# A change to a kernel

A Trainium2 kernel in raw Bass. Each change is traced through the code before it is run; then its result is given, and at the end why.

## The inputs

From the reference program:

~~~python
D_MODEL = 1024
BATCH = 1
SEQ = 512
DEPTH = 1
DEC_BATCH = 8
DEC_SEQ = 8
PAST_LEN = 512
PAGE_SIZE = 128
DA_HEADS = 8
DA_DK = 64
DA_DV = 2 * DA_DK
DA_QK_W = DA_HEADS * 2 * DA_DK
DA_V_W = DA_HEADS * DA_DV
Q_BLOCK = 128
CHUNK = 128
SG_GROUPS = 8
SG_WIDTH = 1024
SG_GDIM = SG_WIDTH // SG_GROUPS
N_MEM = 256
MX_HEADS = 4
MX_DH = 256
MX_W = MX_HEADS * MX_DH
N_BUCKETS = 32
MAX_DISTANCE = 128
N_BRANCH = 3
BR_IN = DA_V_W + SG_WIDTH + MX_W
IN_W = 2 * DA_QK_W + DA_V_W + 2 * SG_WIDTH + MX_W + N_BRANCH * D_MODEL
D_FF = -(-8 * D_MODEL // (3 * 256)) * 256
RMS_EPS = 1e-6
NEG_INF = -1e30
kernel_name = "gated_parallel_diffattn_chunkgmlp_memxattn_step"
_drawn_inputs = setup_inputs
def setup_inputs(seed: int = 0) -> dict:
    key = jax.random.key(seed)
    ks = jax.random.split(key, 32)
    n_pages = PAST_LEN // PAGE_SIZE
    used = DEC_BATCH * n_pages
    n_pool = used + (-(-used // 4))
    f32 = jnp.float32
    def nrm(k, shape, scale=1.0):
        return jax.random.normal(k, shape, f32) * scale
    page_table = jax.random.permutation(ks[7], n_pool)[:used].reshape(DEC_BATCH, n_pages).astype(jnp.int32)
    return {
        "x_prompt": nrm(ks[0], (BATCH, SEQ, D_MODEL)),
        "x_sample": nrm(ks[1], (DEC_BATCH, DEC_SEQ, D_MODEL)),
        "mem_prompt": nrm(ks[2], (BATCH, N_MEM, D_MODEL)),
        "cache_da_k": nrm(ks[3], (DEPTH, n_pool, PAGE_SIZE, DA_HEADS, 2 * DA_DK)),
        "cache_da_v": nrm(ks[4], (DEPTH, n_pool, PAGE_SIZE, DA_HEADS, DA_DV)),
        "cache_mem_k": nrm(ks[5], (DEPTH, DEC_BATCH, N_MEM, MX_HEADS, MX_DH)),
        "cache_mem_v": nrm(ks[6], (DEPTH, DEC_BATCH, N_MEM, MX_HEADS, MX_DH)),
        "page_table": page_table,
        "g_attn": 1.0 + nrm(ks[8], (DEPTH, D_MODEL), 0.05),
        "w_in": nrm(ks[9], (DEPTH, D_MODEL, IN_W), D_MODEL ** -0.5),
        "da_lam": nrm(ks[10], (DEPTH, 4, DA_DK), 0.1),
        "da_subln": 1.0 + nrm(ks[11], (DEPTH, DA_DV), 0.05),
        "rel_bias": nrm(ks[12], (N_BUCKETS, DA_HEADS), 0.5),
        "sg_norm": 1.0 + nrm(ks[13], (DEPTH, SG_WIDTH), 0.05),
        "sg_w": nrm(ks[14], (DEPTH, SG_GROUPS, CHUNK, CHUNK), CHUNK ** -0.5),
        "sg_b": 1.0 + nrm(ks[15], (DEPTH, SG_GROUPS, CHUNK), 0.1),
        "g_mem": 1.0 + nrm(ks[16], (DEPTH, D_MODEL), 0.05),
        "w_mem_kv": nrm(ks[17], (DEPTH, D_MODEL, 2 * MX_W), D_MODEL ** -0.5),
        "w_branch": nrm(ks[18], (DEPTH, BR_IN, D_MODEL), (BR_IN // N_BRANCH) ** -0.5),
        "w_out": nrm(ks[19], (DEPTH, D_MODEL, D_MODEL), D_MODEL ** -0.5),
        "g_ffn": 1.0 + nrm(ks[20], (DEPTH, D_MODEL), 0.05),
        "w_up": nrm(ks[21], (DEPTH, D_MODEL, 2 * D_FF), D_MODEL ** -0.5),
        "w_down": nrm(ks[22], (DEPTH, D_FF, D_MODEL), D_FF ** -0.5),
        "g_final": 1.0 + nrm(ks[23], (D_MODEL,), 0.05),
    }
def setup_inputs(seed=0):
    import zlib
    import numpy as np
    out = dict(_drawn_inputs(seed))
    spreads = {}
    factors = {}
    for name, (base, spread) in spreads.items():
        noise = np.random.default_rng([zlib.crc32(name.encode()), seed]).standard_normal(out[name].shape)
        drawn = base * np.exp(spread * noise) if base else spread * noise
        out[name] = __import__('jax').numpy.asarray(drawn.astype(out[name].dtype))
    for name, factor in factors.items():
        out[name] = (out[name] * factor).astype(out[name].dtype)
    return out
~~~

## The kernel

This version passes the check below. Parts that the changes do not touch are left out, as marked.

~~~python
from contextlib import ExitStack
import concourse.bass as bass
from concourse import mybir
F32 = mybir.dt.float32
F32R = mybir.dt.float32r
I32 = mybir.dt.int32
ALU = mybir.AluOpType
ACT = mybir.ActivationFunctionType
AX = mybir.AxisListType
P = 128
D = 1024
KT = D // P
SEQ = 512
NB, TS = 8, 8
NS = NB * TS
# ... lines 16 to 18 left out
PAST, PAGE = 512, 128
PAGES = PAST // PAGE
KEYS = PAST + TS
# ... lines 22 to 44 left out
def decoder_layer(nc, xT, memT, w_stream, page_table, cache_k, cache_v, mem_k, mem_v, consts,
                  bias_select, params, sg_norm, sg_bias, sg_wT,
                  yT, kT_out, v_out, vs_out, mkT_out, mv_out, vn_out):
    ctx = ExitStack()
    with ctx:
        base = (nc.sbuf_base + 63) // 64 * 64
        top = nc.sbuf_usable_end
        class Region:
            def __init__(self, at):
                self.at = at
            def take(self, name, shape, dtype=F32):
                size = 4
                for n in shape[1:]:
                    size *= n
                t = nc.alloc_sbuf_tensor_at(name, shape, dtype, offset=self.at)
                self.at += (size + 31) // 32 * 32
                assert self.at <= top, (name, self.at, top)
                return t
        whole = Region(base)
        w_raw = whole.take("w_raw", [P, 2, D])
        w_hi = whole.take("w_hi", [P, 2, D], F32R)
        w_lo = whole.take("w_lo", [P, 2, D], F32R)
# ... lines 67 to 69 left out
        pages = whole.take("pages", [1, NB * PAGES], I32)
        lam_w = whole.take("lam_w", [1, 2 * DK + 8])
        diag_at = whole.at
        diag = whole.take("diag", [P, 5, P])
        x_sb = whole.take("x_sb", [P, KT, T])
        h_at = whole.at
        h_hi = whole.take("h_hi", [P, KT, T], F32R)
        h_lo = whole.take("h_lo", [P, KT, T], F32R)
        o_at = whole.at
        o_hi = whole.take("o_hi", [P, KT, T], F32R)
        o_lo = whole.take("o_lo", [P, KT, T], F32R)
        merged_at = whole.at
        merged = whole.take("merged", [P, KT, T])
        z_at = whole.at
        tail = Region(top - 4 * 6 * T - 64)
        tail.at = tail.at // 32 * 32
        tail_at = tail.at
# ... lines 87 to 91 left out
        da = Region(merged_at)
# ... lines 93 to 96 left out
        aT_s = da.take("aT_s", [P, (PAGES + 1) * 64])
        b_sel = Region(da.at).take("b_sel", [BUCKETS + 1, REV])
        masked_s = da.take("masked_s", [64, D])
        o_s = da.take("o_s", [64, 2, DV])
        assert da.at <= z_at
        da = Region(z_at)
        qT = da.take("qT", [P, KT, T])
        kT = da.take("kT", [P, KT, T])
        v_nat = da.take("v_nat", [P, QT + 1, D])
        assert da.at <= tail_at, (da.at, tail_at)
        v_new = Region(tail_at).take("v_new", [P, D])
        turn = scaled
        da = Region(o_at)
# ... lines 110 to 115 stand in the diff
        logit_p = da.take("logit_p", [P, 2, 2, SEQ])
        a_p = da.take("a_p", [P, 2, SEQ])
        aT_p = da.take("aT_p", [P, 2, SEQ])
        o_p = da.take("o_p", [P, 2, SEQ])
        assert da.at <= merged_at
        sg = Region(z_at)
        s_nat = sg.take("s_nat", [P, QT + 1, D])
        s_slot = sg.take("s_slot", [P, 2, QT + 1, P])
        uT = sg.take("uT", [P, KT, T])
        norm_b = sg.take("norm_b", [P, D])
        sgb_b = sg.take("sgb_b", [P, GROUPS, P])
        sg_w = sg.take("sg_w", [P, GROUPS, P])
        sg_ws = Region(diag_at).take("sg_ws", [NS, GROUPS, NS])
        mixed = scaled[:, 0, :]
        assert sg.at <= tail_at, (sg.at, tail_at)
        mx = Region(z_at)
        zmT = mx.take("zmT", [P, KT, T])
        kmT = mx.take("kmT", [P, KT, MEM])
        m_x = Region(mx.at).take("m_x", [P, KT, MEM])
        vm_nat = mx.take("vm_nat", [P, MT, D])
        mx2 = Region(mx.at)
        m_hi = mx.take("m_hi", [P, KT, MEM], F32R)
        m_lo = mx.take("m_lo", [P, KT, MEM], F32R)
        assert mx.at <= tail_at, (mx.at, tail_at)
# ... lines 140 to 144 left out
        mx3 = Region(mx2.at)
        p_m = mx2.take("p_m", [P, QT, MEM])
        pT_m = mx2.take("pT_m", [P, MT, SEQ])
        masked_m = mx3.take("masked_m", [32, D])
        o_m = mx3.take("o_m", [32, 2, MXD])
        assert mx2.at <= tail_at
        mx2 = Region(o_at)
        km_pg = mx2.take("km_pg", [P, 2, KT, MEM])
        vm_pg = mx2.take("vm_pg", [P, 2, MT, D])
        wo = Region(z_at)
        m2_hi = wo.take("m2_hi", [P, KT, T], F32R)
        m2_lo = wo.take("m2_lo", [P, KT, T], F32R)
        assert wo.at <= tail_at
        ff = Region(o_at)
        g_hi = ff.take("g_hi", [P, FT, T], F32R)
        g_lo = ff.take("g_lo", [P, FT, T], F32R)
        assert ff.at <= tail_at, (ff.at, tail_at)
        y_sb = Region(h_at).take("y_sb", [P, KT, T])
# ... lines 163 to 180 left out
        def sem(name):
            return ctx.enter_context(nc.semaphore(name))
# ... lines 183 to 221 left out
        y_ready = sem("y_ready")
        turned = sem("turned")
        nat_done = sem("nat_done")
        o_hi_done = sem("o_hi_done")
        o_lo_done = sem("o_lo_done")
        merged_done = sem("merged_done")
        ffn_hi = sem("ffn_hi")
        ffn_lo = sem("ffn_lo")
        stored = sem("stored")
        vs_stored = sem("vs_stored")
# ... lines 232 to 237 stand in the diff
        s_neg = sem("s_neg")
        s_exp = sem("s_exp")
        s_rc = sem("s_rc")
        s_coef = sem("s_coef")
        s_comb = sem("s_comb")
        s_aT = sem("s_aT")
        s_pv = sem("s_pv")
        s_masked = sem("s_masked")
        s_osum = sem("s_osum")
        s_oss = sem("s_oss")
# ... lines 248 to 251 left out
        s_oout = sem("s_oout")
        p_bias = sems("p_bias")
        p_q = sem("p_q")
# ... lines 255 to 309 left out
        bias_sd = nc.dram_tensor("bias_sd", [HEADS, 2, TS, KEYS], F32, kind="Internal").ap()
        bias_pd = nc.dram_tensor("bias_pd", [HEADS, P, SEQ], F32, kind="Internal").ap()
        def wait(eng, s, value):
            if not isinstance(value, int) or value > 0:
                eng.wait_ge(s, value)
        def settle(eng, i):
            if not isinstance(i, int):
                eng.sem_inc(waits_passed, 1)
# ... lines 318 to 332 left out
        def _(sp):
            def load_w(p, u):
                wait(sp, w_lo_done, p - 1)
                sp.dma_start(w_raw[:, u, :], w_stream[bass.ds(p, 1)].rearrange("a p n -> (a p) n"))\
                    .then_inc(w_loaded[u], 16)
            def stream(start, end):
                with sp.Fori(start // 2, end // 2) as i:
                    for u in range(2):
                        load_w(2 * i + u, u)
            def page_of(b):
                return [sp.value_load(pages[0:1, bass.ds(b * PAGES + j, 1)], min_val=0,
                                      max_val=cache_k.shape[0] - 1) for j in range(PAGES)]
            def key_pages(b, at):
                wait(sp, s_scores, b)
                for j in range(PAGES):
# ... lines 348 to 370 stand in the diff
            sp.dma_start(cst[:, :], consts).then_inc(cst_loaded, 16)
            sp.dma_start(par[:, :], params).then_inc(cst_loaded, 16)
            sp.dma_start(b_sel[:, :], bias_select).then_inc(cst_loaded, 16)
            for u in range(2):
                load_w(u, u)
            sp.dma_start(pages[:, :], page_table).then_inc(cst_loaded, 16)
            sp.wait_ge(line_ready, 2)
            sp.dma_start(line_d, rel_line[:, :]).then_inc(line_stored, 16)
            sp.wait_ge(line_stored, 16)
            for c in range(2):
                sp.dma_start(bias_sd[:, c], bass.AP(tensor=line_d.tensor, offset=TS - 1,
                                                    ap=[[REV, HEADS], [-1, TS], [1, KEYS]]))\
                    .then_inc(bias_skewed, 16)
            sp.dma_start(bias_pd, bass.AP(tensor=line_d.tensor, offset=KEYS - 1 - (SEQ - P),
                                          ap=[[REV, HEADS], [-1, P], [1, SEQ]])).then_inc(bias_skewed, 16)
            stream(2, FIRST["k"])
            sp.wait_ge(bias_skewed, 48)
            sp.wait_ge(cst_loaded, 64)
            sp.dma_start(bias_s[:, :], bias_sd.rearrange("h c t k -> (h c t) k")).then_inc(bias_s_loaded, 16)
            stream(FIRST["k"], FIRST["v"])
            at = page_of(0)
            key_pages(0, at)
            value_pages(0, at)
            stream(FIRST["v"], FIRST["da_branch"] + 2)
            sp.wait_ge(v_zero, 1)
            load_new_values(0)
            load_keys(1)
# ... lines 398 to 408 stand in the diff
            peeled(sp, HEADS // 2, load_bias)
            stream(FIRST["da_branch"] + 2, FIRST["s"])
            sp.wait_ge(o_lo_done, KT)
            sp.wait_ge(stored, 32)
            sp.dma_start(norm_b[:, :], bass.AP(tensor=sg_norm.tensor, offset=0, ap=[[0, P], [1, D]])).then_inc(sg_loaded, 16)
            sp.dma_start(sgb_b[:, :, :], bass.AP(tensor=sg_bias.tensor, offset=0, ap=[[0, P], [P, GROUPS], [1, P]])).then_inc(sg_loaded, 16)
            sp.dma_start(sg_w[:, :, :], sg_wT).then_inc(sg_loaded, 16)
            sp.wait_ge(g_zero, 1)
            for b in range(NB):
                sp.dma_start(sg_ws[b * TS:(b + 1) * TS, :, b * TS:(b + 1) * TS], sg_wT[0:TS, :, 0:TS],
# ... lines 419 to 424 left out
            def load_mem(i):
                for e in range(2):
                    b = 2 * i + e
                    wait(sp, m_scores, b - 1)
                    sp.dma_start(km_pg[:, e], mem_k[bass.ds(b, 1)].rearrange("a p (f m) -> (a p) f m", f=KT))\
                        .then_inc(km_loaded[e], 16)
                    wait(sp, m_pv, b - 1)
                    sp.dma_start(vm_pg[:, e], mem_v[bass.ds(b, 1)].rearrange("a (m p) n -> (a p) m n", p=P))\
# ... lines 433 to 445 left out
        def _(act):
            def split_hi(p, u):
                act.wait_ge(w_loaded[u], 16 * (p // 2 + 1) if isinstance(p, int) else 8 * (p - u) + 16)
# ... lines 449 to 489 left out
            for stage, dst, scale in (("q", qT, DK ** -0.5), ("k", kT, 1.0)):
                with act.Fori(0, 4) as i:
                    for u in range(2):
                        p = FIRST[stage] + 2 * i + u
                        evacuate(p, u, halves(dst[:, bass.ds(2 * i + u, 1), :].rearrange("p a n -> p (a n)")),
# ... lines 495 to 505 left out
            def s_output(b):
                act.wait_ge(s_oT, b + 1)
                nc.scalar.activation(qT[:, :, bass.ds(SEQ + b * TS, TS)],
                                     bank(6)[:, 0:64].rearrange("p (h t) -> p h t", h=HEADS), ACT.Copy,
                                     scale=col(N_SUBG)).then_inc(s_oout, 1)
# ... lines 511 to 514 left out
            def s_body(i):
                for e in range(2):
                    b = 2 * i + e
                    if not isinstance(b, int) or b >= 3:
                        s_output(b - 3)
                    act.wait_ge(s_neg, b + 1)
                    nc.scalar.activation(logit_s[:, e, :], logit_s[:, e, :], ACT.Exp, bias=col(S_NEG),
                                         accum_out=col(S_SUM)).then_inc(s_exp, 1)
                    if not isinstance(b, int) or b >= 2:
                        s_square(b - 2)
            peeled(act, NB // 2, s_body, 2)
            s_output(NB - 3)
# ... lines 527 to 533 stand in the diff
                    m, w = n % 2, (n % 4 + 1) * P
                    act.wait_ge(p_neg, 8 * hp + n + 1)
                    for c in range(2):
                        last = nc.scalar.activation(logit_p[:, m, c, 0:w], logit_p[:, m, c, 0:w], ACT.Exp,
                                                    bias=col(P_NEG + 2 * m + c), accum_out=col(P_SUM + 2 * m + c))
                    last.then_inc(p_exp, 1)
                def turned_probs(n):
                    hp = hp0
                    m, w = n % 2, (n % 4 + 1) * P
                    act.wait_ge(p_turn, 8 * hp + n + 1)
                    wait(act, p_pv, 8 * hp + n - 1)
                    nc.scalar.activation(aT_p[:, m, 0:w], bank(2 + m)[:, 0:w], ACT.Copy).then_inc(p_aT, 1)
                def squares(e, hp):
                    act.wait_ge(p_pv, 8 * hp + 4 * e + 4)
                    for i in range(QT):
                        last = nc.scalar.activation(rms_b[:, i * DV:(i + 1) * DV], bank(e)[:, i * DV:(i + 1) * DV], ACT.Square,
                                                    accum_out=col(P_SS + 4 * e + i))
                    last.then_inc(p_oss, 1)
                def output(e, hp):
                    act.wait_ge(p_oT, 2 * hp + e + 1)
                    nc.scalar.activation(qT[:, bass.ds(2 * hp + e, 1), 0:SEQ].rearrange("p a n -> p (a n)"),
                                         bank(e), ACT.Copy, scale=col(N_SUBG)).then_inc(p_oout, 1)
# ... lines 556 to 574 stand in the diff
            def branch(stage):
                def body(i):
                    p = FIRST[stage] + 2 * i
                    act.wait_ge(acc_free[1], FIRST[stage] // 2 + i)
                    evacuate(p, 0, halves(gate[:, :]), ACT.Sigmoid)
                    split_hi(p + 2, 0)
                    act.wait_ge(mm_done, p + 2)
                    split_hi(p + 3, 1)
                with act.Fori(0, KT) as i:
                    body(i)
# ... lines 585 to 589 left out
            for j in range(QT + 1):
                rows = P if j < QT else NS
                place = s_slot[:, :, :, :].rearrange("p a j d -> p (a j d)") if j == QT else \
                    uT[:, :, :].rearrange("p k n -> p (k n)")[:, j * D:(j + 1) * D]
                last = nc.scalar.activation(place[0:rows, 0:D], s_nat[0:rows, j, :], ACT.Square, accum_out=col(G_SS + j, rows))
            last.then_inc(g_ss, 1)
            act.wait_ge(g_ss, 1)
            with act.Fori(0, 4) as i:
                for u in range(2):
                    p = FIRST["u"] + 2 * i + u
                    evacuate(p, u, halves(uT[:, bass.ds(2 * i + u, 1), :].rearrange("p a n -> p (a n)")),
# ... lines 601 to 610 left out
            def zm_body(i):
                for u in range(2):
                    p = FIRST["zm"] + 2 * i + u
                    evacuate(p, u, halves(zmT[:, bass.ds(2 * i + u, 1), :].rearrange("p a n -> p (a n)")),
# ... lines 615 to 622 left out
            with act.Fori(0, 4) as i:
                for u in range(2):
                    p = FIRST["mk"] + 2 * i + u
                    evacuate(p, u, kmT[:, bass.ds(2 * i + u, 1), :].rearrange("p a n -> p (a n)"), n=1)
                    split_hi(p + 2, u)
            turning("mv", 2 * KT, n=1)
            def m_output(b):
                act.wait_ge(m_oT, b + 1)
                out = zmT[:, :, bass.ds(SEQ + b * TS, TS)].rearrange("p (h f) t -> p f h t", f=2)
# ... lines 632 to 635 left out
            def m_body(i):
                for e in range(2):
# ... lines 638 to 641 left out
                    if not isinstance(i, int):
# ... lines 643 to 649 left out
            def c_output(h):
                act.wait_ge(c_pv, h + 1)
                for f in range(2):
                    last = nc.scalar.activation(zmT[:, bass.ds(2 * h + f, 1), 0:SEQ].rearrange("p a n -> p (a n)"),
                                                bank(f), ACT.Copy)
                last.then_inc(c_oout, 1)
            def c_body(h):
# ... lines 657 to 662 left out
                if not isinstance(h, int):
# ... lines 664 to 677 left out
            def resid_square(n, count):
                wait(act, summed, n + 2 * KT)
                nc.scalar.activation(square[:, :], x_sb[:, bass.ds(n - count, 1), :].rearrange("p a n -> p (a n)"),
# ... lines 681 to 690 left out
            with act.Fori(0, FT) as i:
# ... lines 692 to 698 left out
                nc.scalar.activation(g_hi[:, bass.ds(i, 1), :].rearrange("p a n -> p (a n)"), scaled[:, 0, :],
                                     ACT.Copy).then_inc(ffn_hi, 1)
            def down_body(i):
                for f in range(2):
                    for c in range(3):
                        q = 3 * f + c
                        p = FIRST["down"] + 6 * i + q
                        if isinstance(i, int) and p + 2 >= PANELS:
# ... lines 707 to 716 left out
        def _(dve):
# ... lines 718 to 768 left out
            def turning(stage, nat, count, sampled=True):
                with dve.Fori(0, 4) as i:
                    for u in range(2):
# ... lines 772 to 775 left out
                        last = nc.vector.tensor_copy(nat[:, 0:nt, bass.ds(n * P, P)],
                                                     bank(4 + u)[:, 0:nt * P].rearrange("p (j d) -> p j d", j=nt))
                        if sampled:
                            last = nc.vector.tensor_copy(nat[0:NS, QT, bass.ds(n * P, P)], bank(6 + u)[0:NS, 0:P])
# ... lines 780 to 783 left out
            def s_heads(b):
                dve.wait_ge(s_pv, b + 1)
                nc.vector.tensor_tensor(masked_s[:, :].rearrange("p (h d) -> p h d", h=HEADS),
                                        ps4[0:64, 0:2, :].rearrange("p a (h d) -> p (a h) d", d=DV),
                                        cst[0:64, C_M8:C_M8 + 8].unsqueeze(2).to_broadcast([64, HEADS, DV]),
                                        ALU.mult).then_inc(s_masked, 1)
                dve.wait_ge(s_masked, b + 1)
                nc.vector.tensor_reduce(o_s[:, 0, :], masked_s[:, :].rearrange("p (h d) -> p d h", h=HEADS),
                                        AX.X, ALU.add).then_inc(s_osum, 1)
            def s_norm(b):
                dve.wait_ge(s_orms, b + 1)
                wait(dve, s_oT, b)
                nc.vector.tensor_scalar(o_s[:, 1, :], o_s[:, 0, :], col(S_R, 64), None, ALU.mult)\
                    .then_inc(s_onorm, 1)
            def s_combined(b):
                dve.wait_ge(s_comb, b + 1)
                wait(dve, s_pv, b)
                nc.vector.tensor_copy(aT_s[:, 0:PAGES * 64], bank(2)[:, 0:PAGES * 64])
                nc.vector.tensor_copy(aT_s[0:TS, PAGES * 64:], bank(3)[0:TS, 0:64]).then_inc(s_aT, 1)
            def s_body(i):
                for e in range(2):
                    b = 2 * i + e
                    dve.wait_ge(s_scores, b + 1)
                    wait(dve, s_comb, b - 1)
                    settle(dve, b)
# ... lines 809 to 815 left out
                    if not isinstance(b, int) or b >= 2:
                        s_heads(b - 2)
                    if not isinstance(b, int) or b >= 1:
# ... lines 819 to 821 left out
                    dve.wait_ge(s_rc, b + 1)
                    nc.vector.tensor_scalar(coef_s[:, :], cst[:, C_COMB:C_COMB + 64], col(S_RC), col(N_LAMS),
                                            ALU.mult, ALU.mult).then_inc(s_coef, 1)
                    if not isinstance(b, int) or b >= 2:
                        s_norm(b - 2)
            dve.wait_ge(v_zero, 2)
            dve.wait_ge(bias_s_loaded, 16)
            dve.wait_ge(lam_ready, 4)
            peeled(dve, NB // 2, s_body, 2)
            s_heads(NB - 2)
# ... lines 832 to 838 stand in the diff
                    m, e, w = n % 2, n // 4, (n % 4 + 1) * P
                    dve.wait_ge(p_scores, 8 * hp + n + 1)
                    if n % 4 == 0:
                        dve.wait_ge(p_bias[e], 16 * hp + 16)
                    wait(dve, p_a, 8 * hp + n - 1)
                    settle(dve, hp)
                    for c in range(2):
                        last = nc.vector.tensor_tensor_reduce(
                            out=logit_p[:, m, c, 0:w], in0=bank(4 + 2 * m + c)[:, 0:w],
                            in1=bias_p[:, e, SEQ - w:SEQ], scale=1.0, scalar=NEG, op0=ALU.add, op1=ALU.max,
# ... lines 849 to 853 left out
                def combine(n):
                    hp = hp0
# ... lines 856 to 861 left out
                                            ALU.mult, ALU.mult).then_inc(p_a1, 1)
                    dve.wait_ge(p_a1, 8 * hp + n + 1)
                    nc.vector.scalar_tensor_tensor(a_p[:, m, 0:w], logit_p[:, m, 0, 0:w], col(P_RC + 2 * m),
                                                   a_p[:, m, 0:w], ALU.mult, ALU.add).then_inc(p_a, 1)
                def norm(e, hp):
                    dve.wait_ge(p_orms, 2 * hp + e + 1)
                    nc.vector.tensor_tensor(o_p[:, e, :].rearrange("p (i d) -> p i d", i=QT),
                                            bank(e).rearrange("p (i d) -> p i d", i=QT),
                                            col(P_R + 4 * e, w=4).unsqueeze(2).to_broadcast([P, QT, DV]),
                                            ALU.mult).then_inc(p_onorm, 1)
# ... lines 872 to 888 stand in the diff
                    dve.wait_ge(o_hi_done, count + k + 1)
                    nc.vector.tensor_tensor(o_lo[:, k, :], src[:, k, :], o_hi[:, k, :].bitcast(F32), ALU.subtract)\
                        .then_inc(o_lo_done, 1)
            def branch(stage, first_branch=False):
                with dve.Fori(0, KT) as i:
                    p = FIRST[stage] + 2 * i
                    split_lo(p + 2, 0)
                    split_lo(p + 3, 1)
                    dve.wait_ge(mm_done, p + 2)
                    dve.wait_ge(acc_free[0], FIRST[stage] // 2 + i + 1)
                    into = merged[:, bass.ds(i, 1), :].rearrange("p a n -> p (a n)")
# ... lines 900 to 918 left out
            def gate_mix(n, u):
                dve.wait_ge(g_mix, n + 1)
                dve.wait_ge(acc_free[u], (FIRST["u"] + n) // 2 + 1 if isinstance(n, int)
                            else FIRST["u"] // 2 + (n - u) // 2 + 1)
                wait(dve, g_out, n)
                bias = sgb_b[:, bass.ds(n, 1), :]
# ... lines 925 to 927 left out
                nc.vector.tensor_tensor(mixed[:, SEQ:T].rearrange("p (b t) -> p b t", b=NB),
                                        bank(6 + u)[:, 0:NS].rearrange("p (b t) -> p b t", b=NB),
                                        bias[:, :, 0:TS].to_broadcast([P, NB, TS]), ALU.add).then_inc(g_bias, 1)
                dve.wait_ge(g_bias, n + 1)
                into = uT[:, bass.ds(n, 1), :].rearrange("p a n -> p (a n)")
                nc.vector.tensor_tensor(into, into, mixed[:, :], ALU.mult).then_inc(g_out, 1)
            def u_body(i):
                for u in range(2):
                    split_lo(FIRST["u"] + 2 * i + u + 2, u)
                    if not isinstance(i, int) or u:
# ... lines 938 to 963 left out
            def m_body(i):
                for e in range(2):
# ... lines 966 to 974 left out
                    if not isinstance(i, int) or e:
# ... lines 976 to 997 left out
            with dve.Fori(0, 4) as i:
                for u in range(2):
# ... lines 1000 to 1002 left out
                    into = halves(x_sb[:, bass.ds(2 * i + u, 1), :].rearrange("p a n -> p (a n)"))
# ... lines 1004 to 1006 left out
            with dve.Fori(0, FT) as i:
# ... lines 1008 to 1016 left out
                nc.vector.tensor_tensor(g_lo[:, bass.ds(i, 1), :].rearrange("p a n -> p (a n)"), scaled[:, 0, :],
                                        g_hi[:, bass.ds(i, 1), :].rearrange("p a n -> p (a n)").bitcast(F32),
                                        ALU.subtract).then_inc(ffn_lo, 1)
            def down_body(i):
                for f in range(2):
                    for c in range(3):
                        q = 3 * f + c
                        p = FIRST["down"] + 6 * i + q
                        if isinstance(i, int) and p + 2 >= PANELS:
# ... lines 1026 to 1028 left out
                    into = halves(x_sb[:, bass.ds(2 * i + f, 1), :].rearrange("p a n -> p (a n)"))
# ... lines 1030 to 1039 left out
        def _(pool):
# ... lines 1041 to 1068 left out
            nc.gpsimd.memset(v_new[:, :], 0.0).then_inc(v_zero, 1)
            nc.gpsimd.memset(aT_s[:, PAGES * 64:], 0.0).then_inc(v_zero, 1)
# ... lines 1071 to 1073 left out
            def s_queries(b):
                wait(pool, s_scores, b)
                wait(pool, s_q, 3 * b)
                nc.gpsimd.tensor_copy(k_pg[:, :, PAST:KEYS], kT[:, :, bass.ds(SEQ + b * TS, TS)]).then_inc(s_q, 1)
                for c in range(2):
# ... lines 1079 to 1081 left out
                    nc.gpsimd.tensor_copy(view(q_blk[rows, 0, :], [[P + 2 * TS, HEADS], [1, TS]], c * TS),
                                          qT[rows, :, bass.ds(SEQ + b * TS, TS)]).then_inc(s_q, 1)
# ... lines 1084 to 1087 left out
            pool.dma_start(vs_out, v_nat[0:NS, QT, :]).then_inc(vs_stored, 16)
            pool.dma_start(v_out.rearrange("(j p) n -> p j n", p=P), v_nat[:, 0:QT, :]).then_inc(stored, 16)
            def s_power(b):
                pool.wait_ge(s_oss, b + 1)
                settle(pool, b)
                nc.gpsimd.tensor_scalar(col(S_ST, 64), col(S_SS, 64), 1.0 / DV, EPS, ALU.mult, ALU.add)\
                    .then_inc(s_ost, 1)
                pool.wait_ge(s_ost, b + 1)
                nc.gpsimd.tensor_tensor(col(S_R, 64), col(S_ST, 64), col(N_HALF, 64), ALU.pow).then_inc(s_orms, 1)
            def s_body(b):
                s_queries(b)
                s_power(b - 3)
            s_queries(1)
# ... lines 1101 to 1109 stand in the diff
                    nc.gpsimd.memset(q_z[(1 - c) * DK:(2 - c) * DK, e, c, :], 0.0).then_inc(p_zero, 1)
            def p_queries(hp, e):
                wait(pool, p_scores, 4 * (2 * hp + e - 1))
                for c in range(2):
                    rows = slice(c * DK, (c + 1) * DK)
                    wait(pool, p_q, 4 * hp + 2 * e + c)
                    nc.gpsimd.tensor_copy(q_z[rows, e, c, :],
                                          qT[rows, bass.ds(2 * hp + e, 1), 0:SEQ].rearrange("p a n -> p (a n)"))\
                        .then_inc(p_q, 1)
            def p_power(hp, e, last_pair):
                h = 2 * hp + e
                pool.wait_ge(p_q, 2 * HEADS if last_pair else 4 * hp + 2 * e + 6)
                pool.wait_ge(p_oss, h + 1)
                settle(pool, hp)
                nc.gpsimd.tensor_scalar(col(P_ST, w=4), col(P_SS + 4 * e, w=4), 1.0 / DV, EPS, ALU.mult, ALU.add)\
                    .then_inc(p_ost, 1)
                pool.wait_ge(p_ost, h + 1)
                nc.gpsimd.tensor_tensor(col(P_R + 4 * e, w=4), col(P_ST, w=4), col(N_HALF, w=4), ALU.pow)\
                    .then_inc(p_orms, 1)
            def p_body(hp, last_pair=False):
                for e in range(2):
                    if not last_pair:
                        p_queries(hp + 1, e)
                    p_power(hp, e, last_pair)
# ... lines 1134 to 1139 stand in the diff
            pool.wait_ge(sg_loaded, 48)
            nc.gpsimd.affine_select(out=sg_w[:, :, :], in_=sg_w[:, :, :], compare_op=ALU.is_ge, fill=0.0, base=0,
                                    pattern=[[0, GROUPS], [1, P]], channel_multiplier=-1).then_inc(g_wmask, 1)
            pool.wait_ge(sgs_loaded, 16 * NB)
            nc.gpsimd.affine_select(out=sg_ws[:, :, :], in_=sg_ws[:, :, :], compare_op=ALU.is_ge, fill=0.0, base=0,
                                    pattern=[[0, GROUPS], [1, NS]], channel_multiplier=-1).then_inc(g_wmask, 1)
            pool.wait_ge(g_ss, 1)
            nc.gpsimd.tensor_scalar(col(G_ST, w=5), col(G_SS, w=5), 1.0 / D, EPS, ALU.mult, ALU.add)\
                .then_inc(g_st, 1)
            pool.wait_ge(g_st, 1)
# ... lines 1150 to 1152 left out
            def slots(i):
                for u in range(2):
                    n = 2 * i + u
                    wait(pool, g_mix, n - 1)
                    nc.gpsimd.tensor_copy(s_slot[:, u, 0:QT, :], s_nat[:, 0:QT, bass.ds(n * P, P)])\
                        .then_inc(g_slot, 1)
                    nc.gpsimd.tensor_copy(s_slot[0:NS, u, QT, :], s_nat[0:NS, QT, bass.ds(n * P, P)])\
# ... lines 1160 to 1173 left out
            def m_body(i):
                for e in range(2):
                    b = 2 * i + e
                    wait(pool, m_scores, b - 1)
                    nc.gpsimd.tensor_copy(view(q_mb[:, e, 0, :], [[2 * 32 + TS, MXH], [32, 2], [1, TS]]),
                                          zmT[:, :, bass.ds(SEQ + b * TS, TS)].rearrange("p (h f) t -> p h f t", f=2))\
                        .then_inc(m_q, 1)
            peeled(pool, NB // 2, m_body)
            def c_body(h):
                wait(pool, c_scores, h)
                nc.gpsimd.tensor_copy(q_m[:, :, :], zmT[:, bass.ds(2 * h, 2), 0:SEQ]).then_inc(c_q, 1)
                wait(pool, c_pv, h)
                nc.gpsimd.tensor_copy(v_m[:, :, :], vm_nat[:, :, bass.ds(h * MXD, MXD)]).then_inc(c_v, 1)
# ... lines 1187 to 1205 left out
        def _(pe):
            def panel(p, u, x_hi, x_lo, a=None, nk=KT, k0=0, n=HT, nc_=2, start=True, stop=True):
                a = u if a is None else a
# ... lines 1209 to 1229 left out
            def turn_tile(stage, n, u, count, nt):
                k = (FIRST[stage] + n) // 2 if isinstance(n, int) else FIRST[stage] // 2 + (n - u) // 2
# ... lines 1232 to 1238 left out
            def turning(stage, x_hi, x_lo, count, nt=QT + 1, **kw):
                def body(i):
                    for u in range(2):
                        slot_free(stage, i, u)
                        panel(FIRST[stage] + 2 * i + u, u, x_hi, x_lo, **kw)
                        if not isinstance(i, int) or u:
# ... lines 1245 to 1269 left out
            for half, b in enumerate((7, 3)):
                last = nc.tensor.matmul(bank(b)[0:HEADS, 0:HREV], par[0:BUCKETS + 1, G_REL:G_REL + HEADS],
                                        b_sel[:, half * HREV:(half + 1) * HREV], start=True, stop=True)
# ... lines 1273 to 1284 left out
            def s_score(b):
                pe.wait_ge(k_loaded, 16 * PAGES * (b + 1))
                pe.wait_ge(s_q, 3 * (b + 1))
                wait(pe, s_logit, b)
                for h in range(HEADS):
                    for c in range(2):
                        last = nc.tensor.matmul(acc[0][:, c, 0:HK], q_blk[:, h, :], k_pg[:, h, c * HK:(c + 1) * HK],
                                                start=h == 0, stop=h == HEADS - 1)
                last.then_inc(s_scores, 1)
            def s_combine(b, e):
                pe.wait_ge(s_coef, b + 1)
                wait(pe, s_aT, b)
                for j in range(PAGES):
                    nc.tensor.matmul(bank(2)[:, j * 64:(j + 1) * 64], logit_s[:, e, j * P:(j + 1) * P], coef_s[:, :],
# ... lines 1299 to 1312 stand in the diff
            def s_turn(b):
                pe.wait_ge(s_onorm, b + 1)
                wait(pe, s_oout, b)
                settle(pe, b)
                nc.tensor.transpose(bank(6)[:, 0:64], o_s[:, 1, :], cst[0:64, C_ID:C_ID + 64]).then_inc(s_oT, 1)
            def s_body(i):
                for e in range(2):
                    b = 2 * i + e
                    s_score(b)
                    if not isinstance(b, int) or b >= 3:
                        s_turn(b - 3)
                    if not isinstance(b, int) or b >= 2:
                        s_values(b - 2)
                    if not isinstance(b, int) or b >= 1:
# ... lines 1327 to 1339 stand in the diff
                    m, e, i = n % 2, n // 4, n % 4
                    w = (i + 1) * P
                    pe.wait_ge(p_q, 2 * (2 * hp + e + 1))
                    wait(pe, p_logit, 8 * hp + n - 1)
                    for c in range(2):
                        last = nc.tensor.matmul(bank(4 + 2 * m + c)[:, 0:w], q_z[:, e, c, i * P:(i + 1) * P],
                                                kT[:, bass.ds(2 * hp + e, 1), 0:w].rearrange("p a n -> p (a n)"),
                                                start=True, stop=True)
                    last.then_inc(p_scores, 1)
                def turn_probs(n):
                    hp = hp0
# ... lines 1351 to 1356 left out
                def values(n):
                    hp, n = hp0 + n // 8, n % 8
# ... lines 1359 to 1362 left out
                    for j in range(i + 1):
                        last = nc.tensor.matmul(bank(e)[:, i * DV:(i + 1) * DV], aT_p[:, m, j * P:(j + 1) * P],
                                                v_nat[:, j, bass.ds((2 * hp + e) * DV, DV)],
                                                start=j == 0, stop=j == i)
                    last.then_inc(p_pv, 1)
                def turn_out(e, hp):
                    pe.wait_ge(p_onorm, 2 * hp + e + 1)
                    for i in range(QT):
                        last = nc.tensor.transpose(bank(e)[:, i * P:(i + 1) * P], o_p[:, e, i * DV:(i + 1) * DV], ident)
                    last.then_inc(p_oT, 1)
# ... lines 1373 to 1378 stand in the diff
                        score(n + 2)
                    turn_probs(n)
                    if n > 0 or not first_pair:
# ... lines 1382 to 1388 stand in the diff
                    turn_out(1, hp0)
            pairs(pe, p_body)
            def branch(stage, split):
                def body(i):
                    slot_free(stage, i, 0)
                    panel(FIRST[stage] + 2 * i, 0, h_hi, h_lo)
                    slot_free(stage, i, 1)
                    pe.wait_ge(o_lo_done, split)
                    panel(FIRST[stage] + 2 * i + 1, 1, o_hi, o_lo)
# ... lines 1398 to 1404 left out
            def mix(n, u):
                pe.wait_ge(g_slot, 2 * (n + 1))
                wait(pe, g_bias, n - 1)
                group = bass.ds(n, 1)
# ... lines 1409 to 1414 left out
            def u_body(i):
                for u in range(2):
                    slot_free("u", i, u)
                    panel(FIRST["u"] + 2 * i + u, u, h_hi, h_lo)
                    if not isinstance(i, int) or u:
# ... lines 1420 to 1441 left out
            def m_turn_p(b, e):
                pe.wait_ge(m_p, b + 1)
                wait(pe, m_pT, b)
                settle(pe, b)
# ... lines 1446 to 1449 left out
            def m_values(b, e, i):
# ... lines 1451 to 1453 left out
                for half in range(2):
                    for m in range(MT):
                        last = nc.tensor.matmul(bank(half)[0:32, :], pT_mb[:, e, m * 32:(m + 1) * 32],
                                                vm_pg[:, e, m, half * 512:(half + 1) * 512], start=m == 0, stop=m == 1)
                last.then_inc(m_pv, 1)
            def m_turn_o(b, e):
                pe.wait_ge(m_o, b + 1)
                wait(pe, m_oout, b)
                settle(pe, b)
# ... lines 1463 to 1466 left out
            def m_body(i):
                for e in range(2):
                    b = 2 * i + e
                    m_score(b, e, i)
                    if not isinstance(i, int):
                        m_turn_o(b - 2, e)
                    if not isinstance(i, int) or e:
# ... lines 1474 to 1480 left out
            def c_score(h):
                pe.wait_ge(c_q, h + 1)
                wait(pe, c_exp, h)
                for i in range(QT):
                    for f in range(2):
                        last = nc.tensor.matmul(bank(4 + i // 2)[:, (i % 2) * MEM:(i % 2 + 1) * MEM],
                                                q_m[:, f, i * P:(i + 1) * P],
                                                kmT[:, bass.ds(2 * h + f, 1), :].rearrange("p a n -> p (a n)"),
# ... lines 1489 to 1506 left out
            def c_body(h):
                c_score(h)
                if not isinstance(h, int):
# ... lines 1510 to 1555 left out
def constants():
# ... lines 1557 to 1560 left out
    for h in range(HEADS):
        for m in range(2):
            for t in range(TS):
# ... lines 1564 to 1568 left out
    c[:, C_INVD] = 1.0 / D
    return c
def weight_stream(w_in, w_mem_kv, w_branch, w_out, w_up, w_down):
    import numpy as np
    def panels(w, start=0, n=KT):
        part = w[:, start:start + n * P]
        return part.reshape(KT, P, n, P).transpose(2, 1, 0, 3).reshape(n, P, D)
    def paired(a, b):
        return np.stack([a, b], 1).reshape(2 * a.shape[0], P, D)
    gates = 6 * D
    branches = [paired(panels(w_in, gates + r * D), panels(w_branch[r * D:(r + 1) * D])) for r in range(3)]
    down = w_down.reshape(FT, P, KT, P).transpose(2, 1, 0, 3)
    down = np.concatenate([down, np.zeros((KT, P, 3 * KT - FT, P), w_down.dtype)], 2)
    down = down.reshape(KT, P, 3, D).transpose(0, 2, 1, 3).reshape(3 * KT, P, D)
    return np.ascontiguousarray(np.concatenate([
        panels(w_in, 0, 24), branches[0], panels(w_in, 4 * D), panels(w_in, 3 * D), branches[1],
        panels(w_in, 5 * D), panels(w_mem_kv, 0, 16), branches[2], panels(w_out),
        paired(panels(w_up, 0, FT), panels(w_up, DFF, FT)), down]))
def kernel(x_prompt, x_sample, mem_prompt, cache_da_k, cache_da_v, cache_mem_k, cache_mem_v, page_table,
# ... lines 1588 to 1595 left out
    for at, g in ((G_ATTN, g_attn), (G_MEM, g_mem), (G_FFN, g_ffn), (G_FINAL, g_final)):
        params[:, at:at + KT] = host(g).reshape(KT, P).T
# ... lines 1598 to 1602 left out
    arrays = {
        "xT": np.concatenate([host(x_prompt)[0], host(x_sample).reshape(NS, D)]).T,
# ... lines 1605 to 1609 left out
        "cache_v": host(cache_da_v)[0].reshape(n_pool, PAGE, D),
        "mem_k": host(cache_mem_k)[0].reshape(NB, MEM, KT, P).transpose(0, 3, 2, 1).reshape(NB, P, KT * MEM),
        "mem_v": host(cache_mem_v)[0].reshape(NB, MEM, D),
# ... lines 1613 to 1620 left out
    outputs = {"yT": (D, T), "kT_out": (D, T), "v_out": (SEQ, D), "vs_out": (NS, D), "mkT_out": (D, MEM),
               "mv_out": (MEM, D), "vn_out": (NS, D)}
# ... lines 1623 to 1629 left out
    return (y[0:SEQ].reshape(1, SEQ, D), y[SEQ:T].reshape(NB, TS, D),
            k[0:SEQ].reshape(1, 1, SEQ, HEADS, 2 * DK), got["v_out"].reshape(1, 1, SEQ, HEADS, DV),
            k[SEQ:T].reshape(1, NB, TS, HEADS, 2 * DK), got["vs_out"].reshape(1, NB, TS, HEADS, DV),
            got["mkT_out"].T.reshape(1, 1, MEM, MXH, MXD), got["mv_out"].reshape(1, 1, MEM, MXH, MXD),
            got["vn_out"].reshape(1, NB, TS, D))
~~~

## The check

Each version is built for the chip and then run in the instruction-level simulator with its race detector on. The run must end, and the outputs must be finite and agree with the reference within bounds. A version can fail by a data race, a semaphore race, a deadlock, NaN or inf, wrong values, a read of memory that it has not written, or a refusal by the build. The simulator fills memory that was never written with NaN and refuses most reads of bytes that still belong to an earlier tile. The race detector takes semaphore waits and drains, with what follows from them, as order. Queue order serves between TensorE's matmuls and transposes, except in the row-tile case below; on another engine it does not order a compute instruction's write after an earlier compute instruction's read, whatever the distance. It also counts as data races, when nothing orders them, two engines on one PSUM bank and 32-partition quadrant, reads included; two matmuls from different row tiles of one tiling mode into one bank and quadrant; and two Pool instructions in which different Q7 cores both read or both write the same 16 partitions, the cores being counted from each operand's start partition. A wait on an engine's compute instruction covers its earlier compute instructions. Most reads of SBUF or PSUM bytes last written under another tensor's name are refused, padding included.

## Change 1, to the kernel above

~~~diff
--- before.py
+++ after.py
@@ -110,6 +110,7 @@
         k_pg = da.take("k_pg", [P, HEADS, KEYS])
         v_pg = da.take("v_pg", [P, PAGES, D])
         rel_line = da.take("rel_line", [HEADS, REV])
+        v_late = Region(o_at).take("v_late", [P, PAGES, D])
         da = Region(o_at)
         bias_p = da.take("bias_p", [P, 2, SEQ])
         q_z = da.take("q_z", [P, 2, 2, SEQ])
@@ -232,6 +233,7 @@
         y_stored = sem("y_stored")
         k_loaded = sem("k_loaded")
         v_loaded = sem("v_loaded")
+        v_new_loaded = sem("v_new_loaded")
         s_q = sem("s_q")
         s_scores = sem("s_scores")
         s_logit = sem("s_logit")
@@ -348,23 +350,20 @@
                     sp.dma_start(k_pg[:, :, j * PAGE:(j + 1) * PAGE],
                                  cache_k[bass.ds(at[j], 1)].rearrange("a p (h n) -> (a p) h n", h=HEADS))\
                         .then_inc(k_loaded, 16)
-            def value_pages(b, at):
-                wait(sp, s_pv, b)
+            def value_pages(b, at, pg=v_pg):
                 for j in range(PAGES):
-                    sp.dma_start(v_pg[:, j, :], cache_v[bass.ds(at[j], 1)].rearrange("a p n -> (a p) n"))\
+                    sp.dma_start(pg[:, j, :], cache_v[bass.ds(at[j], 1)].rearrange("a p n -> (a p) n"))\
                         .then_inc(v_loaded, 16)
             def load_new_values(b):
                 if isinstance(b, int):
                     sp.wait_ge(vs_stored, 16)
-                sp.dma_start(v_new[0:TS, :], vs_out[bass.ds(b * TS, TS), :]).then_inc(v_loaded, 16)
+                sp.dma_start(v_new[0:TS, :], vs_out[bass.ds(b * TS, TS), :]).then_inc(v_new_loaded, 16)
             def load_keys(b):
                 key_pages(b, page_of(b))
-            def load_values(b):
-                value_pages(b, page_of(b))
-                load_new_values(b)
             def load_keys_values(bk, bv):
                 at_k, at_v = page_of(bk), page_of(bv)
                 key_pages(bk, at_k)
+                sp.wait_ge(s_pv, bv)
                 value_pages(bv, at_v)
                 load_new_values(bv)
             sp.dma_start(x_sb[:, :, :], xT.rearrange("(k p) n -> p k n", p=P)).then_inc(x_loaded, 16)
@@ -398,11 +397,18 @@
             load_keys(2)
             with sp.Fori(3, NB) as b:
                 load_keys_values(b, b - 2)
-            load_values(NB - 2)
-            load_values(NB - 1)
-            sp.wait_ge(s_oout, NB)
+            late, last = page_of(NB - 2), page_of(NB - 1)
+            sp.wait_ge(s_scores, NB)
+            value_pages(NB - 2, late, v_late)
+            sp.wait_ge(s_pv, NB - 2)
+            load_new_values(NB - 2)
+            value_pages(NB - 1, last)
+            sp.wait_ge(s_pv, NB - 1)
+            load_new_values(NB - 1)
             def load_bias(hp):
                 for e in range(2):
+                    if isinstance(hp, int):
+                        sp.wait_ge(s_pv, NB - 1)
                     wait(sp, p_logit, 4 * (2 * hp + e - 1))
                     sp.dma_start(bias_p[:, e, :], bias_pd[bass.ds(2 * hp + e, 1)].rearrange("a p n -> (a p) n"))\
                         .then_inc(p_bias[e], 16)
@@ -527,7 +533,6 @@
             s_square(NB - 2)
             s_output(NB - 2)
             s_square(NB - 1)
-            s_output(NB - 1)
             def p_body(hp0, last_pair=False):
                 def exps(n):
                     hp, n = hp0 + n // 8, n % 8
@@ -556,19 +561,21 @@
                 first_pair = isinstance(hp0, int) and hp0 == 0
                 if first_pair:
                     exps(0)
+                    s_output(NB - 1)
                 for n in range(8):
                     if n < 7 or not last_pair:
                         exps(n + 1)
                     if n == 1 and not first_pair:
                         squares(1, hp0 - 1)
+                    if n == 0 and not first_pair:
+                        output(0, hp0 - 1)
                     if n == 4 and not first_pair:
                         output(1, hp0 - 1)
                     if n == 5:
                         squares(0, hp0)
-                    if n == 7:
-                        output(0, hp0)
                     turned_probs(n)
                 if last_pair:
+                    output(0, hp0)
                     squares(1, hp0)
                     output(1, hp0)
             pairs(act, p_body)
@@ -832,7 +839,6 @@
             s_combined(NB - 1)
             s_norm(NB - 2)
             s_heads(NB - 1)
-            s_norm(NB - 1)
             def p_body(hp0, last_pair=False):
                 def logits(n):
                     hp, n = hp0 + n // 8, n % 8
@@ -872,17 +878,17 @@
                 first_pair = isinstance(hp0, int) and hp0 == 0
                 if first_pair:
                     logits(0)
+                    s_norm(NB - 1)
                 for n in range(8):
                     if n < 7 or not last_pair:
                         logits(n + 1)
                     combine(n)
                     if n == 2 and not first_pair:
                         norm(1, hp0 - 1)
-                    if n == 5:
+                    if n == 6:
                         norm(0, hp0)
                 if last_pair:
                     norm(1, hp0)
-            dve.wait_ge(s_oout, NB)
             pairs(dve, p_body)
             def o_split(src, count):
                 for k in range(KT):
@@ -1101,9 +1107,9 @@
             s_queries(2)
             with pool.Fori(3, NB) as b:
                 s_body(b)
-            for b in range(NB - 3, NB):
-                s_power(b)
-            pool.wait_ge(s_oout, NB)
+            s_power(NB - 3)
+            s_power(NB - 2)
+            pool.wait_ge(s_pv, NB - 1)
             for e in range(2):
                 for c in range(2):
                     wait(pool, p_zero, 2 * e + c)
@@ -1134,6 +1140,8 @@
             pool.wait_ge(p_zero, 4)
             p_queries(0, 0)
             p_queries(0, 1)
+            pool.wait_ge(p_q, 4)
+            s_power(NB - 1)
             pairs(pool, p_body)
             pool.wait_ge(o_lo_done, KT)
             nc.gpsimd.memset(sg_ws[:, :, :], 0.0).then_inc(g_zero, 1)
@@ -1299,14 +1307,17 @@
                                      start=True, stop=True)
                 nc.tensor.matmul(bank(3)[0:TS, 0:64], logit_s[:, e, PAST:KEYS], coef_s[:, :], start=True, stop=True)\
                     .then_inc(s_comb, 1)
-            def s_values(b):
+            def s_values(b, pg=v_pg):
                 pe.wait_ge(s_aT, b + 1)
-                pe.wait_ge(v_loaded, 16 * (PAGES + 1) * (b + 1))
+                pe.wait_ge(v_loaded, 16 * PAGES * (b + 1))
                 wait(pe, s_masked, b)
                 for half in range(2):
                     cols = slice(half * 512, (half + 1) * 512)
                     for j in range(PAGES + 1):
-                        v = v_pg[:, j, cols] if j < PAGES else v_new[:, cols]
+                        if half == 0 and j == PAGES:
+                            pe.wait_ge(v_new_loaded, 16 * (b + 1))
+                            settle(pe, b)
+                        v = pg[:, j, cols] if j < PAGES else v_new[:, cols]
                         last = nc.tensor.matmul(bank(4 + half)[0:64, :], aT_s[:, j * 64:(j + 1) * 64], v,
                                                 start=j == 0, stop=j == PAGES)
                 last.then_inc(s_pv, 1)
@@ -1327,13 +1338,12 @@
                         s_combine(b - 1, 1 - e)
             peeled(pe, NB // 2, s_body, 2)
             s_turn(NB - 3)
-            s_values(NB - 2)
+            s_values(NB - 2, v_late)
             s_combine(NB - 1, 1)
             s_turn(NB - 2)
             s_values(NB - 1)
-            s_turn(NB - 1)
-            pe.wait_ge(s_oout, NB)
             pe.wait_ge(p_zero, 4)
+            pe.wait_ge(s_masked, NB)
             def p_body(hp0, last_pair=False):
                 def score(n):
                     hp, n = hp0 + n // 8, n % 8
@@ -1373,6 +1383,8 @@
                 first_pair = isinstance(hp0, int) and hp0 == 0
                 if first_pair:
                     score(0)
+                    s_turn(NB - 1)
+                    pe.wait_ge(s_oout, NB)
                     score(1)
                 for n in range(8):
                     if n < 6 or not last_pair:
@@ -1382,7 +1394,7 @@
                         values(n - 1)
                     if n == 3 and not first_pair:
                         turn_out(1, hp0 - 1)
-                    if n == 6:
+                    if n == 7:
                         turn_out(0, hp0)
                 if last_pair:
                     values(7)
~~~

### Trace

Step 1. The hunks in order.
- Tensors: `v_late` [P, PAGES, D] is placed at `o_at`. Semaphore `v_new_loaded` is added.
- SP: `value_pages` loses its wait on `s_pv` and takes `pg`. The `v_new` load counts in `v_new_loaded`. `load_values` goes, and `load_keys_values` waits `s_pv >= bv` itself.
- SP tail: pages of sequence 6 go to `v_late`, pages of sequence 7 to `v_pg`. `s_oout >= NB` goes, and `load_bias` waits `s_pv >= NB - 1` when `hp` is an int.
- ACT: `s_output(7)` moves behind `exps(0)`. `output(0, ...)` moves to the next pair's n == 0, or to the tail.
- DVE: `s_norm(7)` moves behind `logits(0)`, the `s_oout` wait goes, and `norm(0)` moves from n 5 to 6.
- Pool: q_z zeroing now waits `s_pv >= 7`. `s_power(7)` follows the first queries.
- PE: `s_values` waits `v_loaded >= 64(b+1)`, and `v_new_loaded` before the first new-value matmul. `s_turn(7)` sits between `score(0)` and `score(1)`. A wait `s_masked >= 8` is added, and `turn_out(0)` moves to n 7.

Step 2. Where does `v_late` lie? `k_pg` starts at `o_at` (line 109 sets `da = Region(o_at)`) with 8 * 520 * 4 = 16640 bytes per partition. `v_late` has 4 * 1024 * 4 = 16384, so it lies wholly inside `k_pg` and short of `v_pg`. It also covers `bias_p` (0 to 4096), `q_z` (4096 to 12288) and the m = 0 half of `logit_p` (12288 to 16384). No new space is used.

Step 3. May the `v_late` load overwrite keys still in use? SP runs `sp.wait_ge(s_scores, NB)`, and score 7 is the last reader of `k_pg`. That score waited for `k_loaded` and `s_q`, so the earlier writers of those bytes are behind it too. This write is ordered.

Step 4. The loop `sp.Fori(3, NB)`, first trip: b = 3, bv = 1. `s_pv >= 1` means values(0) finished, which itself waited `v_loaded >= 64`. Then 64 more increments bring 128, the number values(1) wants. Middle trip b = 5, bv = 3: `s_pv >= 3`, total 256. Last trip b = 7, bv = 5: `s_pv >= 5`, so values(4) consumed 320, and the new total is 384 for values(5). In each trip only one group of value page loads is in flight. Sequence 0 is loaded unguarded into fresh bytes.

Step 5. `v_new`: loads are issued at `s_pv >= bv`, and for 6 and 7 at `s_pv >= 6` and `s_pv >= 7`. The previous reader is values(bv-1), which also consumed 16 * bv in `v_new_loaded`. One load is in flight at a time, so both count and bytes are ordered.

Step 6. The tail of the page loads, with the same question as in step 4. SP issues, in order:
- after `s_scores >= 8`, four DMAs into `v_late`, each adding 16 to `v_loaded` (384 to 448);
- `sp.wait_ge(s_pv, NB - 2)`, that is 6;
- the `v_new` load of sequence 6;
- `value_pages(NB - 1, last)`, four DMAs into `v_pg`, each adding 16 to the same `v_loaded` (448 to 512);
- only then `sp.wait_ge(s_pv, NB - 1)`.

PE's `s_values(NB - 2, v_late)` waits `v_loaded >= 16 * 4 * 7 = 448`. What establishes that the `v_late` group has landed before the sequence 7 group starts? `s_pv >= 6` is posted by values(5), which waited only for `v_loaded >= 384`, the pages of sequences 0 to 5. It says nothing about the `v_late` DMAs.

Step 7. Could that value of `s_pv` come only after the `v_late` pages by some other road? values(5) is in PE's last peeled trip (b = 7, `s_values(b - 2)`), right after `s_score(7)`, the same score that releases the `v_late` DMAs. It waits on `s_aT`, `v_loaded >= 384`, `s_masked` and `v_new_loaded`, none of which depends on `v_late`. `load_new_values(6)` waits only for `vs_stored`. So both page groups can be in flight at once.

Step 8. Does the SP queue help? The Trainium skill's DMA page states that completion is not FIFO per issuing engine. It warns that with two DMAs in flight on one semaphore, a wait on the earlier total can pass on the later DMA's early increments. Example: 60 of 64 increments of the `v_late` group plus 4 of the `v_pg` group give 448. PE then reads `v_late` while a part of a page has not arrived. The wait at 448 can thus be met by different increments, and with it the write of `v_late` and its read by values(6) are unordered. The version before the change issued sequence 7's pages only after `s_pv >= 7`, which followed the wait for sequence 6. The new placement loses that.

Step 9. The other hunks, for an earlier fault. `q_z` zeroing overlaps `v_late`: `pool.wait_ge(s_pv, NB - 1)` follows values(6), the only reader. `load_bias(0)` carries the same wait. `logit_p` is written after `p_scores`, and score(0) stands behind values(7) on PE, so both `v_late` and `v_pg` are free.

Step 10. PSUM banks at the turn. score(0) writes banks 4 and 5, which values(7) filled and `s_heads(7)` reads; `pe.wait_ge(s_masked, NB)` closes that. `s_turn(7)` writes bank 6, ACT reads it, and `pe.wait_ge(s_oout, NB)` stands before score(1), which takes banks 6 and 7.

Step 11. Is there a waiting cycle? score(0) needs `p_q >= 2` and `p_zero >= 4`, which Pool gives from `s_pv >= 7`. DVE `logits(0)` needs score(0) and `p_bias[0]`. Pool's `s_power(7)` needs `p_q >= 4` and `s_oss >= 8`. ACT's `s_square(7)` is before `exps(0)` and rests on `s_heads(7)`, already issued on DVE. Then `s_norm(7)`, `s_turn(7)` and `s_output(7)` follow in turn. No cycle is seen.

Step 12. The pair loop. `norm(0)` at n 6 precedes the need of `turn_out(0)` at n 7. ACT's `output(0, hp0 - 1)` comes at n 0 before `turned_probs(0)`, so PE's first values of the next pair can be released. The waits inside `values` on `p_oout` are in left-out lines, so their order is not established here. Nothing printed shows a stall.

Step 13. Weighing. The certain structural fault is the shared `v_loaded` with two groups in flight and a wait at 448 between them. Its data side is the unordered `v_late` read, but the root is the count that either group can fill, so a semaphore race is expected to be named first. A data race report is the nearest alternative. Wrong values would need unlucky timing, and the detector should stop the run before that matters.

Verdict before the run: it fails with a semaphore race (chance of passing: 6 in 100).

### Result

The version failed with a semaphore race.

~~~text
SemaphoreRace: SP (I-646) increments semaphore 152:v_loaded from 384 to 400 and is not ordered after PE (I-4781)'s wait for it >= 384, which can be met by SP (I-544) (incremented it to 336), SP (I-549) (incremented it to 352), SP (I-554) (incremented it to 368), SP (I-559) (incremented it to 384) and also by SP (I-549) (incremented it to 352), SP (I-554) (incremented it to 368), SP (I-559) (incremented it to 384) and this update: on hardware the wait may pass after either.
~~~

## Trying a fix

The message pairs SP's step 384 to 400 on `v_loaded`, the first `v_late` page, with PE's wait for 384, which is values(5): 64 * 6. Its counted updates, 336 to 384, are the pages of sequence 5 from the last loop trip. `sp.wait_ge(s_scores, NB)` orders the `v_late` loads only after score 7; PE reaches values(5)'s wait after that score, so three sequence 5 pages plus one `v_late` page can make 384. Adding `value_pages(NB - 2, late, v_late)` on the shared count set this off. Steps 6 to 8 found the same slip one group later, at 448. A repair needs a separate count for `v_late`; waiting for values(5) would undo the early load. Sequence 7 then takes `v_loaded` from 384 to 448, behind `s_pv >= 6`.

~~~diff
--- before.py
+++ after.py
@@ -235,4 +235,5 @@
         v_loaded = sem("v_loaded")
         v_new_loaded = sem("v_new_loaded")
+        v_late_loaded = sem("v_late_loaded")
         s_q = sem("s_q")
         s_scores = sem("s_scores")
@@ -351,8 +352,8 @@
                                  cache_k[bass.ds(at[j], 1)].rearrange("a p (h n) -> (a p) h n", h=HEADS))\
                         .then_inc(k_loaded, 16)
-            def value_pages(b, at, pg=v_pg):
+            def value_pages(b, at, pg=v_pg, loaded=v_loaded):
                 for j in range(PAGES):
                     sp.dma_start(pg[:, j, :], cache_v[bass.ds(at[j], 1)].rearrange("a p n -> (a p) n"))\
-                        .then_inc(v_loaded, 16)
+                        .then_inc(loaded, 16)
             def load_new_values(b):
                 if isinstance(b, int):
@@ -400,5 +401,5 @@
             late, last = page_of(NB - 2), page_of(NB - 1)
             sp.wait_ge(s_scores, NB)
-            value_pages(NB - 2, late, v_late)
+            value_pages(NB - 2, late, v_late, v_late_loaded)
             sp.wait_ge(s_pv, NB - 2)
             load_new_values(NB - 2)
@@ -1308,7 +1309,7 @@
                 nc.tensor.matmul(bank(3)[0:TS, 0:64], logit_s[:, e, PAST:KEYS], coef_s[:, :], start=True, stop=True)\
                     .then_inc(s_comb, 1)
-            def s_values(b, pg=v_pg):
+            def s_values(b, pg=v_pg, loaded=v_loaded, groups=None):
                 pe.wait_ge(s_aT, b + 1)
-                pe.wait_ge(v_loaded, 16 * PAGES * (b + 1))
+                pe.wait_ge(loaded, 16 * PAGES * (b + 1 if groups is None else groups))
                 wait(pe, s_masked, b)
                 for half in range(2):
@@ -1339,8 +1340,8 @@
             peeled(pe, NB // 2, s_body, 2)
             s_turn(NB - 3)
-            s_values(NB - 2, v_late)
+            s_values(NB - 2, v_late, v_late_loaded, 1)
             s_combine(NB - 1, 1)
             s_turn(NB - 2)
-            s_values(NB - 1)
+            s_values(NB - 1, v_pg, v_loaded, NB - 1)
             pe.wait_ge(p_zero, 4)
             pe.wait_ge(s_masked, NB)
~~~

`v_late_loaded` receives only four increments and values(6) waits for all 64. On `v_loaded` the next increment after 384 belongs to sequence 7 and follows `s_pv >= 6`, hence values(5)'s wait; values(7) now wants 448, the exact total. The new risks are one more semaphore and a wrong total, which would deadlock. A second fault in the moved `s_norm`, `s_power` or `output` calls could still show, since some of their waits are left out, but the printed order looks closed. Chance of passing: 82 in 100.

The patched version passed the check.

The pass bears out the separate count, and the patch cures the fault: the `v_late` load is still issued at `s_scores >= NB` and no overlap is given up; the patched version was not run on a chip. Three phrases of the forecast fail. "A repair needs a separate count" is too strict: SP could instead wait for `v_loaded >= 384` before the `v_late` loads and for `v_loaded >= 448` before the pages of sequence 7, so that each group is ordered after the increments that the wait before it counts; that variant was not run. A wrong total "would deadlock" only if too high; too low, it lets values read early. "Some of their waits are left out" is false: `s_norm`, `s_power` and `output` are printed whole.

## Why change 1 failed

A wait on a count stands for its own group only if each later increment is ordered after that wait, or after the increments it counted. Before the change `wait(sp, s_pv, b)` in `value_pages` gave that order, holding each group until the previous sequence's values were done. A chip would be exposed too: the Trainium skill's DMA page reports stale reads on trn2 when two DMAs in flight share a semaphore.

The trace in hindsight. The forecast was right and the mechanism too, but the reported pair was missed. Steps 6 to 8 decided it through sequences 6 and 7 at the wait for 448, and the report came one group earlier. Step 7 held the missing fact, that `s_score(7)` releases the `v_late` DMAs, yet never asked what they do to the wait for 384. In the patched version `v_late_loaded` separates both pairs.

Step 7 is false in "right after `s_score(7)`": `s_turn(4)` stands between them on PE. Its "last peeled trip" is likely wrong too: the guards `not isinstance(b, int) or b >= 3` suggest that the peeled trips are the first ones, and that b = 7 belongs to the loop; the body of `peeled` is left out. Neither slip touches the argument. Step 12 rested on left-out lines, as it says. The pass settles its doubt about a stall, and the cycle question of step 11, for the simulator.

To carry over. When a group of increments on a shared semaphore is released earlier, even into a buffer of its own, test its increments against the wait of the group before it, and the increments of the group after it against its own wait.
